# A change to a kernel

A Trainium2 kernel in raw Bass. Each change is traced through the code before it is run; then its result is given, and at the end why.

## The inputs

From the reference program:

~~~python
D_MODEL = 2048
BATCH = 1
SEQ = 256
DEPTH = 2
CHUNK = 64
N_META = 16
N_MIXERS = 2
N_MLA = (DEPTH + N_MIXERS - 1) // N_MIXERS
N_LRU = DEPTH // N_MIXERS
MLA_HEADS = 16
Q_LORA = 512
KV_LORA = 512
QK_NOPE = 128
QK_ROPE = 64
V_HEAD = 128
ROPE_THETA = 10000.0
Q_BLOCK = 128
D_RNN = D_MODEL
RNN_BLOCKS = 16
RNN_BW = D_RNN // RNN_BLOCKS
CONV_W = 4
LRU_C = 8.0
D_FF = -(-8 * D_MODEL // (3 * 256)) * 256
RMS_EPS = 1e-6
NEG_BIG = -1e30
HEAD_DIM = 64
HALF_DIM = HEAD_DIM // 2
N_MIXERS_2 = 4
N_HEADS_PER_MIXER = 8
MIX_WIDTH = N_MIXERS_2 * N_HEADS_PER_MIXER * HEAD_DIM
IN_COLS = 4 * MIX_WIDTH + N_HEADS_PER_MIXER
N_QK_NORMED = 3
DILATED_SEGMENTS = ((128, 1), (512, 4), (2048, 16))
MOBA_BLOCK = 256
MOBA_TOPK = 3
MOBA_Q_CHUNK = 64
NEG = -1e30
SCALE = HEAD_DIM ** -0.5
_drawn_inputs = setup_inputs
def setup_inputs(seed=0):
    out = dict(first_inputs(seed))
    for name, value in second_inputs(seed + 1).items():
        if name != "x":
            out[name + "_2"] = value
    return out
def setup_inputs(seed=0):
    import zlib
    import numpy as np
    out = dict(_drawn_inputs(seed))
    spreads = {}
    factors = {'norm_mix': 4.079,
     'mla_q_norm': 8.0,
     'mla_kv_norm': 8.0,
     'lru_b_gate_a': 8.0,
     'lru_b_gate_x': 8.0,
     'norm_gain_2': 4.891,
     'q_norm_gain_2': 8.0,
     'k_norm_gain_2': 8.0}
    for name, (base, spread) in spreads.items():
        noise = np.random.default_rng([zlib.crc32(name.encode()), seed]).standard_normal(out[name].shape)
        drawn = base * np.exp(spread * noise) if base else spread * noise
        out[name] = __import__('jax').numpy.asarray(drawn.astype(out[name].dtype))
    for name, factor in factors.items():
        out[name] = (out[name] * factor).astype(out[name].dtype)
    return out
~~~

## The kernel

This version passes the check below. Parts that the changes do not touch are left out, as marked.

~~~python
from contextlib import ExitStack
import concourse.bass as bass
import numpy as np
from concourse import mybir
F32 = mybir.dt.float32
F32R = mybir.dt.float32r
ALU = mybir.AluOpType
ACT = mybir.ActivationFunctionType
X = mybir.AxisListType.X
P = 128
D = 2048
KD = D // P
META = 16
SEQ = 256
T = META + SEQ
EPS = 1e-6
NEG = -1e30
CHUNK = 64
Q_LORA = 512
KV_LORA = 512
# ... lines 21 to 25 left out
VH = 128
# ... lines 27 to 35 left out
RAW = 4
SLOT = 11 * 256
# ... lines 38 to 77 left out
    for q0, _, keys in QT:
# ... lines 79 to 94 left out
def build(nc, xT, vecs, tables, wf, mla_w_in, mla_w_uq, mla_w_ukv, mla_w_o, lru_w_in, lru_y_gates,
          lru_w_o, ffn_w_gu, ffn_w_down, w_in_2, w_out_2, outT):
    VC, NV = vector_columns()
    TC, NT = table_columns()
    with ExitStack() as ctx:
        sems = {}
        def sem(name):
            sems[name] = ctx.enter_context(nc.semaphore(name))
            return sems[name]
        def sb(name, shape, dt=F32, stack=ctx):
            return stack.enter_context(nc.sbuf_tensor(name, shape, dt))
        h = sb("h", [P, KD, T])
        x_hi = sb("x_hi", [P, KD, T], F32R)
        x_lo = sb("x_lo", [P, KD, T], F32R)
        raw = sb("raw", [P, RAW, SLOT])
        w_hi = sb("w_hi", [P, 2, SLOT], F32R)
        w_lo = sb("w_lo", [P, 2, SLOT], F32R)
        tab = sb("tab", [P, NT])
# ... lines 113 to 115 left out
        rstd = sb("rstd", [P, T])
        ones = sb("ones", [P, P])
        xn = sb("xn", [P, 4, T])
        with ExitStack() as s:
            c_hi = sb("c_hi", [P, 2 * NC_LORA, T], F32R, s)
            c_lo = sb("c_lo", [P, 2 * NC_LORA, T], F32R, s)
# ... lines 122 to 127 stand in the diff
            kn = sb("kn", [P, 2, T], F32, s)
            vT = sb("vT", [P, T], F32, s)
            vv = sb("vv", [P, 2, 3, VH], F32, s)
            r1 = sb("r1", [P, T], F32, s)
            r2 = sb("r2", [P, T], F32, s)
# ... lines 133 to 167 left out
        ps = ctx.enter_context(nc.psum_tensor("ps", [P, 8, 512], F32))
        def tb(name, rows=slice(0, P)):
            a, b = TC[name]
            return tab[rows, a:b]
        def vc(name, i=0, n=1):
            if isinstance(i, int):
# ... lines 174 to 179 stand in the diff
        pair_free = [sem("pair0_free"), sem("pair1_free")]
        tables_in = sem("tables_in")
        ones_made = sem("ones_made")
        vecs_in = sem("vecs_in")
        x_in = [sem(f"x_in{i}") for i in range(4)]
# ... lines 185 to 187 left out
        ss_made = sem("ss_made")
        ln_made = sem("ln_made")
        rstd_made = sem("rstd_made")
        xn_made = sem("xn_made")
        xhi_made = sem("xhi_made")
# ... lines 193 to 198 stand in the diff
        qn_made = sem("qn_made")
        qr_out = sem("qr_out")
        q_rot = sem("q_rot")
        r1_made = sem("r1_made")
        qr_made = sem("qr_made")
# ... lines 204 to 276 left out
        def after(place, turns, slots=4, blocks=1):
            return Place(place.n + turns * slots, place.p[0] + turns * blocks, place.p[1] + turns * blocks)
        IN = Place(0, 0, 0)
# ... lines 280 to 294 left out
        class Norm:
            def __init__(self, sq0, a0, n0, x0, hi0):
                self.sq0, self.a0, self.n0, self.x0, self.hi0 = sq0, a0, n0, x0, hi0
            def next(self, chunks, split=True, scaled=True):
# ... lines 299 to 305 stand in the diff
        N_FFN1 = N_MIX1.next(KD, scaled=False)
        N_FIN = N_FFN1.next(KD, scaled=False)
        N_B2 = N_FIN.next(KD, False)
        def unit_kind(u):
# ... lines 310 to 315 left out
        def cols(w, k0, kn, col, n=256):
            v = w.rearrange("(k p) n -> p k n", p=P)[:, k0:k0 + kn, :]
            return v[:, :, col:col + n] if isinstance(col, int) else v[:, :, bass.ds(col, n)]
        def slot_view(t, i, kn, n):
            return t[:, i, 0:kn * n].rearrange("p (k n) -> p k n", k=kn)
        def chunk_at(t, c):
            return t[:, c, :] if isinstance(c, int) else t[:, bass.ds(c, 1), :].rearrange("p o t -> p (o t)")
        W8 = 8 * 256
# ... lines 324 to 327 left out
        def _(sp):
            def load(n, rn, src, kn, width, first=False):
                if not first:
                    sp.wait_ge(lo_made, n - RAW + 1 + 4 * rn)
# ... lines 332 to 343 stand in the diff
            with sp.Fori(0, HEADS // 2) as r:
                for i in range(2):
                    load(HEAD.n + 2 * i, r, cols(mla_w_uq, 0, 4, (2 * r + i) * QK, QK), 4, QK)
                    load(HEAD.n + 2 * i + 1, r, cols(mla_w_ukv, 0, 4, (2 * r + i) * 256, 256), 4, 256)
            def square(place, w):
                with sp.Fori(0, 4) as r:
                    for i in range(4):
                        load(place.n + i, r, cols(w, 8 * (i // 2), 8, 512 * r + 256 * (i % 2)), 8, 256)
            def ffn(f):
                for half in range(2):
                    with sp.Fori(0, FT) as r:
# ... lines 355 to 375 left out
            sp.wait_ge(slot_done, B2.n)
            sp.dma_start(wf_raw[:].rearrange("p a b -> p (a b)"), wf).then_inc(wf_in, 16)
            with sp.Fori(0, 2) as layer:
                with sp.Fori(0, UNITS) as u:
                    for part in range(2):
                        for i in range(4):
                            src = w2[:, bass.ds(KD * layer + 8 * (i // 2), 8),
                                     bass.ds(MIX * (2 * part + i % 2) + 256 * u, 256)]
                            load(B2.n + 4 * part + i, 2 * u + LT * layer, src, 8, 256)
                with sp.Fori(0, 4) as r:
                    for i in range(4):
                        src = wo2[:, bass.ds(KD * layer + 8 * (i // 2), 8), bass.ds(512 * r + 256 * (i % 2), 256)]
                        load(B2.n + 8 * UNITS + i, r + LT * layer, src, 8, 256)
            end = after(B2, 2 * LT)
            sp.wait_ge(pair_free[0], end.p[0])
            sp.wait_ge(pair_free[1], end.p[1])
            sp.dma_start(outT.rearrange("(k p) t -> p k t", p=P), h[:, :, META:T]).then_inc(out_done, 16)
            sp.wait_ge(out_done, 16)
        @block.tensor
# ... lines 395 to 403 stand in the diff
                        for i, (w, a) in enumerate(((hi, a_hi), (hi, a_lo), (lo, a_hi))):
                            if moving_weights:
                                l, r = a[:, k0 + k, c], w[:, k, :]
                            else:
                                l, r = w[:, k, c], a[:, k0 + k, :]
                            mm = pe.matmul(out, l, r, start=first and k == 0 and i == 0,
                                           stop=last and k == kn - 1 and i == 2)
                if more:
                    mm = more()
                mm.then_inc(slot_done, 1)
            def bank(b, n=T, rows=slice(0, P)):
                return ps[rows, b, 0:n]
            def pair_wait(x, count):
                if not isinstance(count, int) or count > 0:
                    pe.wait_ge(pair_free[x], count)
            def turn(place, rn, rp, kn, a_hi, a_lo, tokens, at_chunk=None, behind=None, values=False,
                     more=None):
                for i in range(4):
                    x, last = i % 2, i >= 2
                    if not last:
                        pair_wait(x, place.p[x] + rp)
                    moving = values and x == 0
                    use_slot(place.n + i, rn, kn, 256, kn * last, a_hi, a_lo,
                             [(bank(2 * x + m, 256 if moving else tokens), slice(P * m, P * m + P)) for m in range(2)],
                             not last, last, moving, at_chunk if x == 0 else None, (more or {}).get(i))
                    if behind and i in behind:
                        behind[i]()
            def turns(place, count, kn, a_hi, a_lo, tokens, at_chunk=None, behind=None, add=0):
                turn(place, add, add, kn, a_hi, a_lo, tokens, at_chunk, behind)
                with pe.Fori(1, count) as r:
                    turn(place, r + add, r + add, kn, a_hi, a_lo, tokens)
            def sum_squares(nm, blocks, tokens, b=4, sym=0):
                pe.wait_ge(acc_made, nm.a0 + blocks + 1 + 9 * sym)
                for i in range(2):
                    mm = pe.matmul(bank(b, tokens), ones[:], acc[:, i, 0:tokens], start=i == 0, stop=i == 1)
                mm.then_inc(ss_made, 1)
            def normed(nm, sym=0):
                def at_chunk(k):
# ... lines 442 to 458 stand in the diff
                pair_wait(0, HEAD.p[0] + hs + 2 * r)
                use_slot(HEAD.n + 2 * hs, r, 4, QK, 0, *cq,
                         [(bank(0), slice(0, P)), (bank(1), slice(ROPE, QK))], True, True)
                if hs == 0:
                    pe.wait_ge(x_ready, N_KV.hi0 + NC_LORA)
                pair_wait(1, HEAD.p[1] + hs + 2 * r)
                n = HEAD.n + 2 * hs + 1
                pe.wait_ge(lo_made, n + 1 + 4 * r)
                hi, lo = slot_view(w_hi, n % 2, 4, 256), slot_view(w_lo, n % 2, 4, 256)
                passes = ((hi, ck[0]), (hi, ck[1]), (lo, ck[0]))
                for k in range(4):
                    for i, (w, a) in enumerate(passes):
# ... lines 471 to 477 stand in the diff
                mm.then_inc(slot_done, 1)
            def turn_values(hs, r):
                pe.wait_ge(vt_out, hs + 1 + 2 * r)
                for tt in range(3):
                    tn = min(P, T - P * tt)
                    mm = pe.transpose(ps[0:tn, 3, VH * tt:VH * tt + VH], vT[:, P * tt:P * tt + tn], tb("ident"))
                mm.then_inc(v_turned, 1)
            def scores(hs, r):
                u = hs % 2
                if hs == 0:
                    pe.wait_ge(kr_made, 1)
                pe.wait_ge(qr_made, hs + 1 + 2 * r)
                pe.wait_ge(kn_out, hs + 1 + 2 * r)
# ... lines 491 to 497 stand in the diff
                pe.wait_ge(mp_made, hs + 1 + 2 * r)
                idn = TC["ident"][0]
                for i, (q0, row, keys) in enumerate(QT):
                    a, b = QV[i]
                    rows = slice(row, row + b - a)
                    base = (0, 128, 384)[i]
                    for kt in range(-(-keys // P)):
                        n = min(P, keys - P * kt)
                        out = (ps[0:n, 6, a:b], ps[0:n, 6, T + a - 80:T + b - 80], ps[0:n, 7, 384:448])[kt]
                        mm = pe.transpose(out, ms[rows, base + P * kt:base + P * kt + n],
                                          tab[rows, idn + row:idn + row + b - a])
                mm.then_inc(mpt_made, 1)
            def values(hs, r):
                u = hs % 2
                pe.wait_ge(mpt_out, hs + 1 + 2 * r)
                pe.wait_ge(pair_free[1], HEAD.p[1] + hs + 1 + 2 * r)
# ... lines 514 to 523 left out
            pe.wait_ge(x_ready, N_Q.hi0 + NC_LORA)
# ... lines 525 to 545 left out
            def lru_turn(r, at_chunk=None):
                turn(LRU, LRT * r, LRT * r, 8, xh, xl, T, at_chunk,
                     {1: lambda: sum_squares(N_MIX1, 8, T)} if at_chunk else None)
                def gates(x):
# ... lines 550 to 552 left out
                    for c in range(2):
                        pe.wait_ge(xc_ready, 2 * x + c + 1 + 4 * r)
                        for g in range(2):
                            at = slice(W8 + P * (2 * c + g), W8 + P * (2 * c + g + 1))
                            hi, lo = w_hi[:, n % 2, at], w_lo[:, n % 2, at]
                            for i, (w, a) in enumerate(((hi, xc_hi), (hi, xc_lo), (lo, xc_hi))):
                                mm = pe.matmul(bank(4 + 2 * c + g), w, a[:, 2 * x + c, :], start=i == 0, stop=i == 2)
# ... lines 560 to 574 left out
            with pe.Fori(0, 2) as layer:
                def scores2(u):
# ... lines 577 to 581 left out
                    for hd in range(4):
                        rows = slice(64 * (hd % 2), 64 * (hd % 2) + 64)
                        q, k = qk[rows, hd // 2, :], qk[rows, 2 + hd // 2, :]
                        if m == 1:
                            pe.matmul(ps[:, 4 + hd, 0:256], k[:, 0:P], q, start=True, stop=True)
                            mm = pe.matmul(ps[:, 4 + hd, 256:384], k[:, P:256], q[:, P:256], start=True, stop=True)
# ... lines 588 to 590 left out
                        mm = pe.matmul(low, q[:, 0:P], k[:, 0:P], start=True, stop=not forget)
# ... lines 592 to 596 left out
                        mm = pe.matmul(high, q[:, P:256], k, start=True, stop=not forget)
                        if forget:
                            pe.matmul(high[:, 0:P], of(0), tb("upto8"), start=False, stop=False)
                            pe.matmul(high[:, P:256], of(0), tb("ones8"), start=False, stop=False)
                            mm = pe.matmul(high[:, P:256], of(1), tb("upto8"), start=False, stop=True)
                    mm.then_inc(s_made, 1)
                def turn_probs2(u):
                    if unit_kind(u)[0] == 1:
                        pe.wait_ge(sp_made, before(u, STICK) + 1 + 2 * layer)
                        for hd in range(4):
# ... lines 607 to 609 left out
                            mm = pe.matmul(ps[:, 4 + hd, 256:384], tb("after"), w[:, 256:384], start=True, stop=True)
                        mm.then_inc(after_made, 1)
                    else:
                        pe.wait_ge(p_made, 2 * (before(u, NORMED) + 1 + PER_LAYER[NORMED] * layer))
                        for hd in range(4):
                            for a in (0, 128, 256):
                                mm = pe.transpose(ps[:, 4 + hd, a:a + P], s2[:, hd, a:a + P], tb("ident"))
                        mm.then_inc(pt_made, 1)
                def values2(u):
                    pe.wait_ge(pt_ready, 2 * (u + 1 + UNITS * layer))
                    for hd in range(4):
# ... lines 621 to 624 left out
                        mm = pe.matmul(out[:, P:256], v2[:, 1, vh], p2[:, hd, 256:384], start=False, stop=True)
                    mm.then_inc(o_made, 1)
                def head_squares(u):
                    if unit_kind(u)[1]:
                        pe.wait_ge(sq2_made, before(u, NORMED) + 1 + PER_LAYER[NORMED] * layer)
                        for x in range(2):
                            mm = pe.matmul(ps[:, 5 + x, :], tb("pairs"),
                                           t1[:, 2 * x:2 * x + 2, :].rearrange("p a t -> p (a t)"), start=True, stop=True)
                        mm.then_inc(ss2_made, 1)
                def rotate(u):
                    if unit_kind(u)[2]:
                        pe.wait_ge(y2_made, before(u, ROTATED) + 1 + PER_LAYER[ROTATED] * layer)
                        for x in range(2):
                            mm = pe.matmul(ps[:, 6 + x, :], tb("swap"),
# ... lines 639 to 642 left out
                for u in range(UNITS):
                    place = after(B2, 2 * u)
                    turn(place, rl, rl, 8, xh2, xl2, SEQ, normed(N_B2, layer) if u == 0 else None)
                    if u == 0:
# ... lines 647 to 649 left out
                        for k in range(1, KD):
                            pe.matmul(ps[0:8, 7, 0:SEQ], wf_hl[:, k, 0:8], xl2[:, k, :], start=False, stop=False)
                            mm = pe.matmul(ps[0:16, 7, 0:SEQ], wf_hl[:, k, :], xh2[:, k, :], start=False, stop=k == KD - 1)
# ... lines 653 to 655 left out
                    def turn_forget():
                        pe.wait_ge(fT_made, 1 + layer)
                        for tt in range(2):
                            for part in range(2):
                                mm = pe.matmul(ps[:, 4, 8 * tt:8 * tt + 8], fT[:, P * tt:P * tt + P],
# ... lines 661 to 675 left out
                    behind = {0: behind_first, 2: lambda u=u: rotate(u)}
# ... lines 677 to 689 left out
        def _(act):
            def hi(n, rn, width):
                act.wait_ge(landed[n % RAW], 16 * (n // RAW + 1) + 16 * rn)
                if n >= 2:
                    act.wait_ge(slot_done, n - 1 + 4 * rn)
                act.activation(w_hi[:, n % 2, 0:width], raw[:, n % RAW, 0:width], ACT.Copy).then_inc(hi_made, 1)
            def square(nm, src, b, tokens, sym=0):
                if b >= 2:
                    act.wait_ge(acc_made, nm.a0 + b + 9 * sym)
                act.activation(sq[:, b % 2, :, 0:tokens], src, ACT.Square).then_inc(sq_made, 1)
            def rsqrt(nm, width, tokens, b=4, sym=0):
                act.wait_ge(ss_made, nm.n0 + 1 + sym)
                act.activation(rstd[:, 0:tokens], ps[:, b, 0:tokens], ACT.Ln, bias=EPS, scale=1.0 / width).then_inc(ln_made, 1)
                act.wait_ge(ln_made, nm.n0 + 1 + sym)
                act.activation(rstd[:, 0:tokens], rstd[:, 0:tokens], ACT.Exp, scale=-0.5).then_inc(rstd_made, 1)
            def upper(nm, chunks, to, tokens, sym=0, behind=None):
                for c in range(chunks):
                    act.wait_ge(xn_made, nm.x0 + c + 1 + 16 * sym)
                    act.activation(to[:, c, 0:tokens], xn[:, c % 4, 0:tokens], ACT.Copy).then_inc(xhi_made, 1)
                    if behind:
                        behind(c)
            def split(src, blocks, tokens):
                for b in blocks:
                    act.activation(x_hi[:, 2 * b:2 * b + 2, 0:tokens], src[:, 2 * b:2 * b + 2, :], ACT.Copy).then_inc(sp_hi, 1)
# ... lines 714 to 716 left out
            def turn(place, rn, width, read_out, tail, before_last=None):
                hi(place.n + 2, rn, width)
                if before_last:
                    before_last()
                hi(place.n + 3, rn, width)
                if tail:
                    hi(place.n + 4, rn, tail)
                read_out(0)
                if tail:
                    hi(place.n + 5, rn, tail)
                read_out(1)
            def nothing(x):
                pass
            def turns(place, count, width, read_out=lambda r: nothing, tail=None, add=0, begin=0):
                with act.Fori(begin, count - 1) as r:
                    turn(place, r + add, width, read_out(r), width)
                turn(place, count - 1 + add, width, read_out(count - 1), tail)
            def squares_of(place, nm, tokens, add=0, sym=0):
                def of(r):
                    def one(x):
                        act.wait_ge(pair_free[x], place.p[x] + 1 + r + add)
                        act.activation(sq[:, x, :, 0:tokens], h[:, bass.ds(4 * r + 2 * x, 2), T - tokens:T],
# ... lines 739 to 750 stand in the diff
                    src = ps[:, 2 * x:2 * x + 2, 0:T]
                    act.activation(cr[:, 4 * t + 2 * x:4 * t + 2 * x + 2, :], src, ACT.Copy)
                    act.wait_ge(acc_made, nm.a0 + 1)
                    act.activation(sq[:, x, :, :], src, ACT.Square).then_inc(sq_made, 1)
# ... lines 755 to 773 stand in the diff
                act.wait_ge(mpt_made, hs + 1 + 2 * r)
                act.activation(mpt[:, 0:464], ps[:, 6, 0:464], ACT.Copy)
                act.activation(mpt[0:16, 464:528], ps[0:16, 7, 384:448], ACT.Copy).then_inc(mpt_out, 1)
            def exps(hs, r):
                act.wait_ge(ms_max, hs + 1 + 2 * r)
                for i, (a, b) in enumerate(((0, 128), (128, 384), (384, 656))):
                    e = act.activation(ms[:, a:b], ms[:, a:b], ACT.Exp, bias=mstat[:, 0, i:i + 1], accum_out=mstat[:, 1, i:i + 1])
                e.then_inc(ms_exp, 1)
            def head_result(hs, r):
                act.wait_ge(mo_made, hs + 1 + 2 * r)
                dst = chunk_at(x_hi, hs if isinstance(r, int) else 2 * r + hs)
                act.activation(dst, ps[:, 7, 0:T], ACT.Copy).then_inc(mo_hi, 1)
            def head_step(hs, r, widths=(4 * QK, 4 * 256)):
                u = hs % 2
                hi(HEAD.n + 2 * hs + 2, r, widths[0])
                act.wait_ge(slot_done, HEAD.n + 2 * hs + 1 + 4 * r)
                act.activation(qn[:, u, :], ps[:, 0, 0:T], ACT.Copy).then_inc(qn_made, 1)
                act.wait_ge(kn_done, hs + 1 + 2 * r)
                act.activation(kn[:, u, :], ps[:, 2, 0:T], ACT.Copy).then_inc(kn_out, 1)
                hi(HEAD.n + 2 * hs + 3, r, widths[1])
                act.wait_ge(slot_done, HEAD.n + 2 * hs + 2 + 4 * r)
                act.activation(vT[:], ps[:, 3, 0:T], ACT.Copy).then_inc(vt_out, 1)
# ... lines 796 to 798 left out
                act.activation(vv[:, u, 0:2, :], ps[:, 3, 0:2 * VH].rearrange("p (a v) -> p a v", a=2), ACT.Copy)
                act.activation(vv[0:16, u, 2, :], ps[0:16, 3, 2 * VH:3 * VH], ACT.Copy).then_inc(pair_free[1], 1)
# ... lines 801 to 805 left out
                head_step(1, r)
                head_step(2, r)
            head_step(HEADS - 1, 0, (W8, W8))
            hi(WO.n + 2, 0, W8)
# ... lines 810 to 818 stand in the diff
                    turn(place, r, width, squares(r), width)
                hi(place.n + 2, 3, width)
                hi(place.n + 3, 3, width)
                scaled_upper(nm, range(8), gain, tokens)
# ... lines 823 to 825 left out
                scaled_upper(nm, range(8, 12), gain, tokens)
                squares(3)(1)
                scaled_upper(nm, range(12, 16), gain, tokens)
# ... lines 829 to 836 left out
            def ffn(f, nm, tokens, next_norm, next_gain):
                for half in range(2):
                    place = up_place(f, half)
                    base = FT * (2 * f + half)
                    def read_out(r):
                        def one(x):
                            if x == 0:
                                act.wait_ge(pair_free[0], place.p[0] + r + 1)
                                act.activation(sil[:, :, 0:tokens], sil[:, :, 0:tokens], ACT.Silu).then_inc(sil_made, 1)
                            else:
                                act.wait_ge(gated_made, base + r + 1)
                                act.activation(hid_hi[:, bass.ds(2 * r, 2), 0:tokens], gated[:, :, 0:tokens],
                                               ACT.Copy).then_inc(hidhi_made, 1)
# ... lines 850 to 869 left out
            def gate_functions(r, chunks):
                act.wait_ge(sig_made, 4 * r + chunks[-1] + 1)
                for c in chunks:
                    k = 4 * r + c
                    for to, row in ((la, 1), (lb, 2), (lt, 3)):
                        e = act.activation(to[:, c, :], lr[:, c, :], ACT.Tanh if row == 3 else ACT.Exp,
                                           scale=lvec[:, row, k:k + 1] if isinstance(k, int) else lvec[:, row, bass.ds(k, 1)])
# ... lines 877 to 885 left out
            def lru_turn(r, first, before_tail=None):
# ... lines 887 to 891 left out
                def sigmoids(x):
                    act.wait_ge(slot_done, LRU.n + 4 + x + 3 + 4 * rn)
                    for c in (2 * x, 2 * x + 1):
                        for g, to in enumerate((lr, li)):
                            s = act.activation(to[:, c, :], ps[:, 4 + 2 * (c % 2) + g, 0:T], ACT.Sigmoid,
                                               bias=vc(("b_ga", "b_gx")[g], c + 4 * r))
# ... lines 898 to 954 left out
            with act.Fori(0, 2) as layer:
# ... lines 956 to 960 left out
                def exps2(u):
# ... lines 962 to 969 left out
                    for hd in range(4):
                        for i, (a, b) in enumerate(((0, 128), (128, 384))):
                            e = act.activation(s2[:, hd, a:b], s2[:, hd, a:b], ACT.Exp,
                                               bias=st2[:, 0, 4 * i + hd:4 * i + hd + 1],
# ... lines 974 to 982 left out
                for u in range(UNITS):
# ... lines 984 to 1012 left out
                    def values_gates(x):
                        act.wait_ge(slot_done, n + 4 + x + 3 + 4 * rl)
                        if x == 0:
                            act.activation(v2[:], ps[:, 0:2, 0:256], ACT.Copy).then_inc(pair_free[0], 1)
                        else:
                            if u > 0:
                                act.wait_ge(y_made, u + UNITS * layer)
                            act.activation(g2[:], ps[:, 2:4, 0:SEQ], ACT.Silu).then_inc(pair_free[1], 1)
# ... lines 1021 to 1038 left out
        def _(dve):
            def lo(n, rn, width):
                dve.wait_ge(hi_made, n + 1 + 4 * rn)
                dve.tensor_tensor(w_lo[:, n % 2, 0:width], raw[:, n % RAW, 0:width],
                                  w_hi[:, n % 2, 0:width].bitcast(F32), ALU.subtract).then_inc(lo_made, 1)
            def clear(nm, sym=0):
                if nm.n0 > 0:
                    dve.wait_ge(ss_made, nm.n0 + sym)
                dve.memset(acc[:], 0.0).then_inc(acc_made, 1)
            def accumulate(nm, b, tokens, sym=0):
                dve.wait_ge(sq_made, nm.sq0 + b + 1 + 8 * sym)
                dve.wait_ge(acc_made, nm.a0 + b + 1 + 9 * sym)
# ... lines 1051 to 1057 stand in the diff
                                      hi_to[:, c, 0:tokens].bitcast(F32), ALU.subtract).then_inc(x_ready, 1)
                for c in range(chunks):
                    dst = xn[:, c % 4, 0:tokens] if lo_to is not None else src[:, c, :]
                    dve.scalar_tensor_tensor(dst, src[:, c, :], gain(c), rstd[:, 0:tokens],
                                             ALU.mult, ALU.mult).then_inc(xn_made, 1)
                    if lo_to is not None and c > 0:
                        lower(c - 1)
                    if behind:
                        behind(c)
                if lo_to is not None:
                    lower(chunks - 1)
            def split(src, blocks, tokens, count):
                for b in blocks:
                    dve.wait_ge(sp_hi, count + b + 1)
                    dve.tensor_tensor(x_lo[:, 2 * b:2 * b + 2, 0:tokens], src[:, 2 * b:2 * b + 2, :],
                                      x_hi[:, 2 * b:2 * b + 2, 0:tokens].bitcast(F32), ALU.subtract).then_inc(sp_ready, 1)
# ... lines 1074 to 1076 left out
            def turn(place, rn, width, read_out, tail):
                lo(place.n + 2, rn, width)
                lo(place.n + 3, rn, width)
                if tail:
                    lo(place.n + 4, rn, tail)
                read_out(0)
                if tail:
                    lo(place.n + 5, rn, tail)
                read_out(1)
# ... lines 1086 to 1089 left out
            def add_residual(place, tokens, nm=None, add=0, sym=0):
                def of(r):
                    def one(x):
# ... lines 1093 to 1095 left out
                        if nm is not None and not (isinstance(r, int) and r == 0 and x == 0):
                            b = 2 * r + x - 1
                            dve.wait_ge(sq_made, b + (nm.sq0 + 1) + 8 * sym)
                            dve.wait_ge(acc_made, b + (nm.a0 + 1) + 9 * sym)
                            dve.tensor_tensor(acc[:, :, 0:tokens], acc[:, :, 0:tokens],
                                              sq[:, 1 - x, :, 0:tokens], ALU.add).then_inc(acc_made, 1)
# ... lines 1102 to 1111 left out
            def into_norm(place, width, nm, gain, tokens, begin=0):
                ro = add_residual(place, tokens, nm)
                def scaled_lower(chunks):
                    for c in chunks:
                        dve.wait_ge(xhi_made, nm.hi0 + c + 1)
                        dve.scalar_tensor_tensor(x_lo[:, c, 0:tokens], h[:, c, T - tokens:T], gain(c),
                                                 x_hi[:, c, 0:tokens].bitcast(F32), ALU.mult, ALU.subtract).then_inc(x_ready, 1)
# ... lines 1119 to 1127 left out
                lo(place.n + 5, 3, W8)
                ro(3)(1)
                scaled_lower(range(8, 12))
                accumulate(nm, 7, tokens)
                scaled_lower(range(12, 16))
# ... lines 1133 to 1150 stand in the diff
                accumulate(N_KV, x, T)
# ... lines 1152 to 1157 stand in the diff
            top = slice(64, P)
            dve.wait_ge(tables_in, 16)
            cosq, sinq = tb("cos", top), tb("sin", top)
            dve.wait_ge(pair_free[0], 3)
            dve.tensor_tensor(r1[top, :], kr_raw[top, :], cosq, ALU.mult).then_inc(kr_part, 1)
            dve.wait_ge(kr_rot, 1)
            dve.tensor_tensor(r2[top, :], ps[top, 6, 0:T], sinq, ALU.mult).then_inc(kr_part, 1)
            dve.wait_ge(kr_part, 2)
            dve.tensor_tensor(kr[top, :], r1[top, :], r2[top, :], ALU.add).then_inc(kr_made, 1)
            def head_result(hs, r):
                dve.wait_ge(mo_hi, hs + 1 + 2 * r)
                k = hs if isinstance(r, int) else 2 * r + hs
                dve.tensor_tensor(chunk_at(x_lo, k), ps[:, 7, 0:T], chunk_at(x_hi, k).bitcast(F32),
                                  ALU.subtract).then_inc(mo_ready, 1)
            def head_step(hs, r, widths=(4 * QK, 4 * 256)):
                dve.wait_ge(slot_done, HEAD.n + 2 * hs + 1 + 4 * r)
                dve.tensor_copy(qr_raw[top, :], ps[top, 1, 0:T]).then_inc(qr_out, 1)
                dve.wait_ge(qr_out, hs + 1 + 2 * r)
                dve.tensor_tensor(r1[top, :], qr_raw[top, :], cosq, ALU.mult).then_inc(r1_made, 1)
                lo(HEAD.n + 2 * hs + 2, r, widths[0])
                dve.wait_ge(q_rot, hs + 1 + 2 * r)
                dve.wait_ge(qn_made, hs + 1 + 2 * r)
                dve.tensor_tensor(r2[top, :], ps[top, 1, 0:T], sinq, ALU.mult).then_inc(pair_free[0], 1)
                dve.wait_ge(pair_free[0], HEAD.p[0] + hs + 1 + 2 * r)
                dve.wait_ge(r1_made, hs + 1 + 2 * r)
                dve.tensor_tensor(qr[top, :], r1[top, :], r2[top, :], ALU.add).then_inc(qr_made, 1)
# ... lines 1184 to 1188 left out
                dve.scalar_tensor_tensor(ms[:, AB:AB + T], ps[:, 5, 0:T], MLA_SCALE, tab[:, ma + AB:ma + AB + T],
                                         ALU.mult, ALU.add).then_inc(ms_masked, 1)
# ... lines 1191 to 1216 left out
            def ffn_gain(f):
                return lambda c: vc("norm_ffn", KD * f + c)
            into_norm(WO, W8, N_FFN0, ffn_gain(0), T, 1)
            def ffn(f, nm, tokens, next_norm, next_gain):
                for half in range(2):
                    place = up_place(f, half)
                    base = FT * (2 * f + half)
                    def read_out(r):
# ... lines 1225 to 1231 stand in the diff
                            dve.wait_ge(slot_done, place.n + 4 + 4 * r)
                            dve.tensor_tensor(gated[:, :, 0:tokens], ps[:, 2:4, 0:tokens], rms(tokens),
                                              ALU.mult).then_inc(pair_free[1], 1)
                            dve.wait_ge(pair_free[1], place.p[1] + 1 + r)
                            dve.wait_ge(sil_made, base + 1 + r)
# ... lines 1237 to 1240 left out
                            dve.tensor_tensor(hid_lo[:, at, 0:tokens], gated[:, :, 0:tokens],
                                              hid_hi[:, at, 0:tokens].bitcast(F32), ALU.subtract).then_inc(hid_ready, 1)
# ... lines 1243 to 1256 left out
            def factors():
# ... lines 1258 to 1263 left out
                e, s, s_s, sp = (lvec[:, i, :] for i in (1, 2, 4, 5))
# ... lines 1265 to 1278 left out
                dve.tensor_scalar(lvec[:, 3, :], sp, LRU_C, None, ALU.mult).then_inc(lvec_chain, 1)
            def scan_arguments(r):
                dve.wait_ge(abt_made, 2 + 2 * r)
                dve.tensor_tensor(xc[:], xc[:], li[:], ALU.mult)
                dve.scalar_tensor_tensor(lb[:], lb[:], 1.0, lt[:], ALU.add, ALU.mult).then_inc(arg_made, 1)
            def scans(r):
# ... lines 1285 to 1287 left out
                for c in range(4):
                    dve.tensor_tensor_scan(xc[:, c, :], la[:, c, :], lb[:, c, :], 0.0,
                                           ALU.mult, ALU.add).then_inc(scan_step, 1)
# ... lines 1291 to 1293 left out
                    two = yb[:, bass.ds(4 * r + 2 * i, 2), :]
                    dve.tensor_tensor(two, two, xc[:, 2 * i:2 * i + 2, META:T], ALU.mult).then_inc(lru_out, 1)
            def lru_turn(r, first, before_tail=None):
                rn = LRT * r
# ... lines 1298 to 1304 stand in the diff
                    dve.wait_ge(pair_free[x], LRU.p[x] + 1 + rn)
                    for w in range(CONV):
                        for c in range(2):
                            chunk = 2 * x + c
                            src, dst = xb[:, chunk, w:w + T], xc[:, chunk, :]
                            wv = vc("conv_w", KD * w + chunk + 4 * r)
                            if w == 0:
                                i = dve.tensor_scalar(dst, src, wv, vc("conv_b", chunk + 4 * r), ALU.mult, ALU.add)
# ... lines 1313 to 1316 left out
                def conv_lower(x):
                    for c in (2 * x, 2 * x + 1):
                        dve.wait_ge(xch_made, c + 1 + 4 * r)
                        dve.tensor_tensor(xc_lo[:, c, :], xc[:, c, :], xc_hi[:, c, :].bitcast(F32),
                                          ALU.subtract).then_inc(xc_ready, 1)
# ... lines 1322 to 1376 left out
            with dve.Fori(0, 2) as layer:
# ... lines 1378 to 1441 left out
                for u in range(UNITS):
# ... lines 1443 to 1462 left out
                    else:
                        dve.wait_ge(f_turned, 1 + layer)
                        bias = vec[:, bass.ds(VC["fb2"] + 8 * layer, 8)].unsqueeze(1).broadcast_to([P, 2, 8])
# ... lines 1466 to 1550 left out
~~~

## The check

Each version is built for the chip and then run in the instruction-level simulator with its race detector on. The run must end, and the outputs must be finite and agree with the reference within bounds. A version can fail by a data race, a semaphore race, a deadlock, NaN or inf, wrong values, a read of memory that it has not written, or a refusal by the build. The simulator fills memory that was never written with NaN and refuses most reads of bytes that still belong to an earlier tile. The race detector takes semaphore waits and drains, with what follows from them, as order. Queue order serves between TensorE's matmuls and transposes, except in the row-tile case below; on another engine it does not order a compute instruction's write after an earlier compute instruction's read, whatever the distance. It also counts as data races, when nothing orders them, two engines on one PSUM bank and 32-partition quadrant, reads included; two matmuls from different row tiles of one tiling mode into one bank and quadrant; and two Pool instructions in which different Q7 cores both read or both write the same 16 partitions, the cores being counted from each operand's start partition. A wait on an engine's compute instruction covers its earlier compute instructions. Most reads of SBUF or PSUM bytes last written under another tensor's name are refused, padding included.

## Change 1, to the kernel above

~~~diff
--- before.py
+++ after.py
@@ -122,6 +122,9 @@
             cr = sb("cr", [P, 2 * NC_LORA, T], F32, s)
             kr_raw = sb("kr_raw", [P, T], F32, s)
             kr = sb("kr", [P, T], F32, s)
+            rmix = sb("rmix", [P, T], F32, s)
+            eps_r = sb("eps_r", [P, T], F32, s)
+            mean_eps = sb("mean_eps", [P, T], F32, s)
             qn = sb("qn", [P, 2, T], F32, s)
             qr_raw = sb("qr_raw", [P, T], F32, s)
             qr = sb("qr", [P, T], F32, s)
@@ -174,6 +177,11 @@
                 return vec[:, VC[name] + i:VC[name] + i + n]
             return vec[:, bass.ds(VC[name] + i, n)]
         landed = [sem(f"landed{i}") for i in range(RAW)]
+        first_in = sem("first_in")
+        first_hi = sem("first_hi")
+        first_lo = sem("first_lo")
+        rmix_made = sem("rmix_made")
+        eps_added = sem("eps_added")
         hi_made = sem("hi_made")
         lo_made = sem("lo_made")
         slot_done = sem("slot_done")
@@ -193,6 +201,7 @@
         x_ready = sem("x_ready")
         sp_hi = sem("sp_hi")
         sp_ready = sem("sp_ready")
+        rope_padded = sem("rope_padded")
         kr_rot = sem("kr_rot")
         kr_part = sem("kr_part")
         kr_made = sem("kr_made")
@@ -299,7 +308,7 @@
                 b = chunks // 2
                 return Norm(self.sq0 + b, self.a0 + b + 1, self.n0 + 1, self.x0 + chunks * scaled, self.hi0 + chunks * split)
         N_MIX0 = Norm(0, 0, 0, 0, 0)
-        N_Q = N_MIX0.next(KD)
+        N_Q = N_MIX0.next(KD, scaled=False)
         N_KV = N_Q.next(NC_LORA)
         N_FFN0 = N_KV.next(NC_LORA)
         N_MIX1 = N_FFN0.next(KD, scaled=False)
@@ -332,12 +341,20 @@
                 sp.dma_start(slot_view(raw, n % RAW, kn, width), src).then_inc(landed[n % RAW], 16)
             def latents(t):
                 for i in range(4):
-                    load(4 * t + i, 0, cols(mla_w_in, 8 * (i // 2), 8, 512 * t + 256 * (i % 2)), 8, 256, t == 0)
+                    load(4 * t + i, 0, cols(mla_w_in, 8 * (i // 2), 8, 512 * t + 256 * (i % 2)), 8, 256)
             xv = xT.rearrange("(k p) t -> p k t", p=P)
-            for i in range(4):
+            def tokens_in(i):
                 sp.dma_start(h[:, 4 * i:4 * i + 4, :], xv[:, 4 * i:4 * i + 4, :]).then_inc(x_in[i], 16)
+            tokens_in(0)
             sp.dma_start(vec[:], vecs).then_inc(vecs_in, 16)
-            latents(0)
+            sp.dma_start(slot_view(raw, 0, 8, 256)[:, 0:4, :], cols(mla_w_in, 0, 4, 0)).then_inc(first_in, 16)
+            sp.dma_start(slot_view(raw, 0, 8, 256)[:, 4:8, :], cols(mla_w_in, 4, 4, 0)).then_inc(landed[0], 16)
+            tokens_in(1)
+            load(1, 0, cols(mla_w_in, 0, 8, 256), 8, 256, True)
+            tokens_in(2)
+            load(2, 0, cols(mla_w_in, 8, 8, 0), 8, 256, True)
+            tokens_in(3)
+            load(3, 0, cols(mla_w_in, 8, 8, 256), 8, 256, True)
             sp.dma_start(tab[:], tables).then_inc(tables_in, 16)
             latents(1)
             load(8, 0, cols(mla_w_in, 0, KD, Q_LORA + KV_LORA - ROPE, P), KD, P)
@@ -395,9 +412,12 @@
         def _(pe):
             def use_slot(n, rn, kn, width, k0, a_hi, a_lo, outs, first, last, moving_weights=False, at_chunk=None,
                          more=None):
-                pe.wait_ge(lo_made, n + 1 + 4 * rn)
+                if n != IN.n:
+                    pe.wait_ge(lo_made, n + 1 + 4 * rn)
                 hi, lo = slot_view(w_hi, n % 2, kn, width), slot_view(w_lo, n % 2, kn, width)
                 for k in range(kn):
+                    if n == IN.n and k % 4 == 0:
+                        pe.wait_ge((first_lo, lo_made)[k // 4], 1)
                     if at_chunk is not None:
                         at_chunk(k0 + k)
                     for out, c in outs:
@@ -442,17 +462,18 @@
                     pe.wait_ge(x_ready, nm.hi0 + k + 1 + 16 * sym)
                 return at_chunk
             xh, xl = x_hi[:, :, :], x_lo[:, :, :]
-            swap_top = tab[64:P, TC["swap"][0]:TC["swap"][1]]
+            swap = tb("swap")
             pe.wait_ge(ones_made, 1)
-            sum_squares(N_MIX0, 8, T)
             turn(IN, 0, 0, 8, xh, xl, T, normed(N_MIX0))
+            sum_squares(N_MIX0, 8, T, 6)
             turn(Place(4, 1, 1), 0, 0, 8, xh, xl, T, behind={1: lambda: sum_squares(N_Q, 2, T, 4)})
             pe.wait_ge(pair_free[0], 2)
             use_slot(8, 0, KD, P, 0, xh, xl, [(bank(0), slice(0, P))], True, True)
             sum_squares(N_KV, 2, T, 5)
             pe.wait_ge(tables_in, 16)
+            pe.wait_ge(rope_padded, 4)
             pe.wait_ge(pair_free[0], 3)
-            pe.matmul(bank(6), swap_top, kr_raw[64:P, :], start=True, stop=True).then_inc(kr_rot, 1)
+            pe.matmul(bank(6), swap, kr_raw[:], start=True, stop=True).then_inc(kr_rot, 1)
             cq = (c_hi[:, 0:NC_LORA, :], c_lo[:, 0:NC_LORA, :])
             ck = (c_hi[:, NC_LORA:, :], c_lo[:, NC_LORA:, :])
             def project(hs, r):
@@ -471,7 +492,7 @@
                         mm = pe.matmul(bank(2), w[:, k, 0:P], a[:, k, :], start=k == 0 and i == 0, stop=k == 3 and i == 2)
                 mm.then_inc(kn_done, 1)
                 pe.wait_ge(qr_out, hs + 1 + 2 * r)
-                pe.matmul(bank(1), swap_top, qr_raw[64:P, :], start=True, stop=True).then_inc(q_rot, 1)
+                pe.matmul(bank(1), swap, qr_raw[:], start=True, stop=True).then_inc(q_rot, 1)
                 for k in range(4):
                     for i, (w, a) in enumerate(passes):
                         mm = pe.matmul(bank(3), w[:, k, P:2 * P], a[:, k, :], start=k == 0 and i == 0, stop=k == 3 and i == 2)
@@ -491,7 +512,7 @@
                 for i, (q0, _, keys) in enumerate(QT):
                     out = (ps[:, 4, 0:128], ps[:, 4, 128:384], ps[:, 5, 0:T])[i]
                     pe.matmul(out, qn[:, u, q0:q0 + P], kn[:, u, 0:keys], start=True, stop=False)
-                    mm = pe.matmul(out, qr[64:P, q0:q0 + P], kr[64:P, 0:keys], start=False, stop=True)
+                    mm = pe.matmul(out, qr[:, q0:q0 + P], kr[:, 0:keys], start=False, stop=True)
                 mm.then_inc(ms_made, 1)
             def turn_probs(hs, r):
                 pe.wait_ge(mo_ready, hs + 1 + 2 * r)
@@ -739,12 +760,30 @@
                                        ACT.Square).then_inc(sq_made, 1)
                     return one
                 return of
-            for b in range(8):
-                act.wait_ge(x_in[b // 2], 16)
+            def scaled_upper(nm, chunks, gain, tokens):
+                for c in chunks:
+                    act.activation(x_hi[:, c, 0:tokens], h[:, c, T - tokens:T], ACT.Copy, scale=gain(c)).then_inc(xhi_made, 1)
+            def mix_gain(c):
+                return vc("norm_mix", c)
+            act.wait_ge(vecs_in, 16)
+            act.wait_ge(x_in[0], 16)
+            scaled_upper(N_MIX0, range(4), mix_gain, T)
+            act.wait_ge(first_in, 16)
+            act.activation(w_hi[:, 0, 0:W8 // 2], raw[:, 0, 0:W8 // 2], ACT.Copy).then_inc(first_hi, 1)
+            act.wait_ge(landed[0], 16)
+            act.activation(w_hi[:, 0, W8 // 2:W8], raw[:, 0, W8 // 2:W8], ACT.Copy).then_inc(hi_made, 1)
+            act.wait_ge(x_in[1], 16)
+            scaled_upper(N_MIX0, range(4, 8), mix_gain, T)
+            hi(1, 0, W8)
+            for b in range(4):
                 square(N_MIX0, h[:, 2 * b:2 * b + 2, :], b, T)
-            rsqrt(N_MIX0, D, T)
-            hi(0, 0, W8)
-            upper(N_MIX0, KD, x_hi, T, behind=lambda c: hi(1, 0, W8) if c == 4 else None)
+            act.wait_ge(x_in[2], 16)
+            scaled_upper(N_MIX0, range(8, 12), mix_gain, T)
+            hi(2, 0, W8)
+            act.wait_ge(x_in[3], 16)
+            scaled_upper(N_MIX0, range(12, 16), mix_gain, T)
+            for b in range(4, 8):
+                square(N_MIX0, h[:, 2 * b:2 * b + 2, :], b, T)
             for t, nm in enumerate((N_Q, N_KV)):
                 def latents(x):
                     act.wait_ge(slot_done, 4 * t + x + 3)
@@ -755,19 +794,30 @@
                     act.wait_ge(sq_made, nm.sq0 + x + 1)
                     act.sem_inc(pair_free[x], 1)
                 if t == 0:
-                    turn(IN, 0, W8, latents, W8)
+                    hi(3, 0, W8)
+                    hi(4, 0, W8)
+                    latents(0)
+                    hi(5, 0, W8)
+                    latents(1)
+                    act.wait_ge(ss_made, N_MIX0.n0 + 1)
+                    act.activation(rmix[:], ps[:, 6, 0:T], ACT.Ln, bias=EPS, scale=1.0 / D).then_inc(ln_made, 1)
+                    act.wait_ge(ln_made, N_MIX0.n0 + 1)
+                    act.activation(rmix[:], rmix[:], ACT.Exp, scale=-0.5).then_inc(rmix_made, 1)
                 else:
                     hi(6, 0, W8)
                     hi(7, 0, W8)
                     hi(8, 0, KD * P)
                     latents(0)
                     latents(1)
-            rsqrt(N_Q, Q_LORA, T, 4)
+            def latent_rsqrt(nm):
+                act.wait_ge(eps_added, nm.n0)
+                act.activation(rstd[:], mean_eps[:], ACT.Ln).then_inc(ln_made, 1)
+                act.wait_ge(ln_made, nm.n0 + 1)
+                act.activation(rstd[:], rstd[:], ACT.Exp, scale=-0.5).then_inc(rstd_made, 1)
+            latent_rsqrt(N_Q)
             upper(N_Q, NC_LORA, c_hi[:, 0:NC_LORA, :], T)
             hi(HEAD.n, 0, 4 * QK)
-            act.wait_ge(slot_done, 9)
-            act.activation(kr_raw[64:P, :], ps[64:P, 0, 0:T], ACT.Copy).then_inc(pair_free[0], 1)
-            rsqrt(N_KV, KV_LORA, T, 5)
+            latent_rsqrt(N_KV)
             upper(N_KV, NC_LORA, c_hi[:, NC_LORA:, :], T)
             hi(HEAD.n + 1, 0, 4 * 256)
             def probs_out(hs, r):
@@ -810,9 +860,6 @@
             probs_out(HEADS - 1, 0)
             hi(WO.n + 3, 0, W8)
             head_result(HEADS - 1, 0)
-            def scaled_upper(nm, chunks, gain, tokens):
-                for c in chunks:
-                    act.activation(x_hi[:, c, 0:tokens], h[:, c, T - tokens:T], ACT.Copy, scale=gain(c)).then_inc(xhi_made, 1)
             def into_norm(place, width, nm, gain, tokens, begin=0):
                 squares = squares_of(place, nm, tokens)
                 with act.Fori(begin, 3) as r:
@@ -1051,7 +1098,7 @@
                 dve.tensor_tensor(acc[:, :, 0:tokens], acc[:, :, 0:tokens],
                                   sq[:, b % 2, :, 0:tokens], ALU.add).then_inc(acc_made, 1)
             def norm(nm, src, chunks, gain, hi_to, lo_to, tokens, sym=0, behind=None):
-                dve.wait_ge(rstd_made, nm.n0 + 1 + sym)
+                dve.wait_ge(rstd_made, nm.n0 + sym)
                 def lower(c):
                     dve.wait_ge(xhi_made, nm.hi0 + c + 1 + 16 * sym)
                     dve.tensor_tensor(lo_to[:, c, 0:tokens], xn[:, c % 4, 0:tokens],
@@ -1133,18 +1180,46 @@
             def rms(tokens):
                 return rstd[:, 0:tokens].unsqueeze(1).broadcast_to([P, 2, tokens])
             dve.memset(ones[:], 1.0).then_inc(ones_made, 1)
+            for t in (kr_raw, kr, qr_raw, qr):
+                dve.memset(t[0:64, :], 0.0).then_inc(rope_padded, 1)
             clear(N_MIX0)
-            for b in range(8):
-                accumulate(N_MIX0, b, T)
-            lo(0, 0, W8)
             dve.sem_inc(mo_ready, 1)
             dve.wait_ge(vecs_in, 16)
-            norm(N_MIX0, h, KD, lambda c: vc("norm_mix", c), x_hi, x_lo, T,
-                 behind=lambda c: lo(1, 0, W8) if c == 4 else None)
+            def mix_lower(chunks):
+                for c in chunks:
+                    dve.wait_ge(xhi_made, c + 1)
+                    dve.scalar_tensor_tensor(x_lo[:, c, :], h[:, c, :], vc("norm_mix", c), x_hi[:, c, :].bitcast(F32),
+                                             ALU.mult, ALU.subtract).then_inc(x_ready, 1)
+            mix_lower(range(4))
+            dve.wait_ge(first_hi, 1)
+            dve.tensor_tensor(w_lo[:, 0, 0:W8 // 2], raw[:, 0, 0:W8 // 2], w_hi[:, 0, 0:W8 // 2].bitcast(F32),
+                              ALU.subtract).then_inc(first_lo, 1)
+            dve.wait_ge(hi_made, 1)
+            dve.tensor_tensor(w_lo[:, 0, W8 // 2:W8], raw[:, 0, W8 // 2:W8], w_hi[:, 0, W8 // 2:W8].bitcast(F32),
+                              ALU.subtract).then_inc(lo_made, 1)
+            mix_lower(range(4, 8))
+            lo(1, 0, W8)
+            for b in range(4):
+                accumulate(N_MIX0, b, T)
+            mix_lower(range(8, 12))
+            lo(2, 0, W8)
+            mix_lower(range(12, 16))
+            lo(3, 0, W8)
+            for b in range(4, 8):
+                accumulate(N_MIX0, b, T)
             clear(N_Q)
-            turn(IN, 0, W8, lambda x: accumulate(N_Q, x, T), W8)
+            dve.tensor_scalar(eps_r[:], ps[:, 6, 0:T], EPS / D, EPS * EPS, ALU.mult, ALU.add)
+            lo(4, 0, W8)
+            accumulate(N_Q, 0, T)
+            lo(5, 0, W8)
+            accumulate(N_Q, 1, T)
             lo(6, 0, W8)
             clear(N_KV)
+            def latent_mean(nm, b):
+                dve.wait_ge(ss_made, nm.n0 + 1)
+                dve.scalar_tensor_tensor(mean_eps[:], ps[:, b, 0:T], 1.0 / Q_LORA, eps_r[:],
+                                         ALU.mult, ALU.add).then_inc(eps_added, 1)
+            latent_mean(N_Q, 4)
             lo(7, 0, W8)
             lo(8, 0, KD * P)
             for x in range(2):
@@ -1152,6 +1227,10 @@
             norm(N_Q, cr[:, 0:NC_LORA, :], NC_LORA, lambda c: vc("q_norm", c),
                  c_hi[:, 0:NC_LORA, :], c_lo[:, 0:NC_LORA, :], T)
             lo(HEAD.n, 0, 4 * QK)
+            dve.wait_ge(slot_done, 9)
+            dve.wait_ge(rmix_made, 1)
+            dve.tensor_tensor(kr_raw[64:P, :], ps[64:P, 0, 0:T], rmix[64:P, :], ALU.mult).then_inc(pair_free[0], 1)
+            latent_mean(N_KV, 5)
             norm(N_KV, cr[:, NC_LORA:, :], NC_LORA, lambda c: vc("kv_norm", c),
                  c_hi[:, NC_LORA:, :], c_lo[:, NC_LORA:, :], T)
             lo(HEAD.n + 1, 0, 4 * 256)
@@ -1225,7 +1304,7 @@
                         def one(x):
                             if x == 0:
                                 dve.wait_ge(slot_done, place.n + 3 + 4 * r)
-                                dve.wait_ge(rstd_made, nm.n0 + 1)
+                                dve.wait_ge(rstd_made, nm.n0)
                                 dve.tensor_tensor(sil[:, :, 0:tokens], ps[:, 0:2, 0:tokens], rms(tokens),
                                                   ALU.mult).then_inc(pair_free[0], 1)
                                 return
@@ -1298,7 +1377,7 @@
                 def x_half(x):
                     dve.wait_ge(slot_done, LRU.n + x + 3 + 4 * rn)
                     if first:
-                        dve.wait_ge(rstd_made, N_MIX1.n0 + 1)
+                        dve.wait_ge(rstd_made, N_MIX1.n0)
                     dve.tensor_tensor(xb[:, 2 * x:2 * x + 2, CONV - 1:], ps[:, 2 * x:2 * x + 2, 0:T], rms(T),
                                       ALU.mult).then_inc(pair_free[x], 1)
                 def conv(x):
~~~

### Trace

1. The hunks in order.
- SBUF: `rmix`, `eps_r`, `mean_eps`, each [P, 272] F32, 1088 bytes per partition, in the scoped stack.
- New semaphores `first_in`, `first_hi`, `first_lo`, `rmix_made`, `eps_added`, `rope_padded`.
- `N_Q = N_MIX0.next(KD, scaled=False)`: x0 of later norms drops by 16.
- SP: interleaved loads, slot 0 split into two DMAs on `first_in` and `landed[0]`.
- PE: `use_slot` waits per half for slot 0; `sum_squares(N_MIX0, 8, T, 6)` follows the IN turn; rope matmuls and score matmuls go to 128 rows.
- ACT: direct scaled `x_hi`, squares, `rmix`, `latent_rsqrt`; the `kr_raw` copy leaves; `scaled_upper` moves.
- DVE: `norm` waits `nm.n0 + sym`; pads; `mix_lower`; split lo; `eps_r`; `latent_mean`; `kr_raw` product; two `rstd_made` waits fall by one.

2. Algebra. The latents are projected from x·gain without rstd, so c' = c/r with r = rmix. The wanted norm is c/sqrt(mean(c²)+EPS) = c'/sqrt(mean(c'²)+EPS/r²). 1/r² = ss/D+EPS, so the added term is EPS·ss/D + EPS². The code has `EPS / D, EPS * EPS`, with ss in bank 6. This agrees. `mean_eps` uses 1/Q_LORA, and KV_LORA is also 512. The key rope part is multiplied by `rmix`. EPS² = 1e-12 is representable in fp32.

3. Norm counters. `rstd_made`: formerly N_MIX0 gave 1, N_Q 2, N_KV 3. Now N_MIX0 increments `rmix_made` instead, so N_Q gives 1 and N_Q.n0 = 1: wait `nm.n0 + sym` = 1. N_KV: n0 = 2, wait 2. N_FFN0: n0 = 3, wait 3, its third increment. N_MIX1 and later follow. `ln_made`: rmix's Ln gives 1 and waits N_MIX0.n0+1 = 1; N_Q waits 2; unchanged. `ss_made`: N_MIX0 1, N_Q 2, N_KV 3. Are other readers of `rstd_made` in omitted lines? Lines 1378 to 1441 and others are omitted; whether they wait on it is not printed. A wait left at n0+1 there would be visible as a change only if it needed one; printed calls all use the shifted form.

4. `xn_made`: N_MIX0 now writes none. N_Q.x0 = 0, `upper` waits c+1; N_KV.x0 = 4. `xhi_made`: N_MIX0 16 increments, N_Q.hi0 = 16. `x_ready` 16 from `mix_lower`. `hi0` still counts chunks. These counts agree. xn slot reuse: DVE writes xn[c%4] for N_Q without a previous user; for N_KV c=0 it overwrites slot 0 read by ACT's upper and DVE's lower of N_Q. `lower` waits xhi_made, so ACT's reads of all four are covered. The DVE's own read of xn[3] in `lower(3)` precedes a DVE write of xn[3] in N_KV. Between them lie waits, such as `slot_done` and `rstd_made`; `lower(2)`'s `xhi_made` does not cover it. What does: latent_rsqrt(N_KV) waits `eps_added` = 2, incremented by `latent_mean(N_KV, 5)`, a DVE instruction after `lower(3)`; `rstd_made` 2 then follows from ACT. "A wait on an engine's compute instruction covers its earlier compute instructions", so it is closed.

5. `eps_added`: latent_rsqrt(N_Q) waits nm.n0 = 1, N_KV waits 2. `latent_mean(N_Q, 4)` makes 1, `latent_mean(N_KV, 5)` makes 2. Reuse of `mean_eps`: the second write follows norm(N_Q), which waited `rstd_made` 1, after ACT's Ln read. Closed. `rstd` reuse: ACT writes it for N_KV after `eps_added` 2, issued behind norm(N_Q)'s reads. Closed.

6. `eps_r` reads bank 6 with `dve.tensor_scalar(eps_r[:], ps[:, 6, 0:T], ...)`. Who orders it after the sum? The preceding `clear(N_Q)` does `if nm.n0 > 0: dve.wait_ge(ss_made, nm.n0 + sym)`, n0 = 1, so waits 1, met by sum_squares(N_MIX0). Closed for the read-after-write. Next suspicion: bank 6 is also read by ACT: `act.activation(rmix[:], ps[:, 6, 0:T], ACT.Ln...)` after `wait_ge(ss_made, N_MIX0.n0 + 1)`. Both engines read the same bank, all four quadrants, and the check counts reads against reads. What orders ACT behind DVE or DVE behind ACT?
ACT order: hi(3), hi(4), latents(0), hi(5), latents(1), wait ss_made 1, Ln. DVE order: clear(N_Q), eps_r, lo(4), accumulate(N_Q,0), lo(5), accumulate(N_Q,1).
hi(5) waits `slot_done` n−1 = 4. Slot 4's matmuls wait `lo_made` 5 by `pe.wait_ge(lo_made, n + 1 + 4 * rn)`. `hi(5)` → slot_done ≥ 4 means slots 0 to 3 done only. latents(0) waits `slot_done` 3 with t=0, x=0; latents(1) waits 4. latents also have `act.wait_ge(acc_made, nm.a0 + 1)`, with a0 = 9: acc_made ≥ 10 is clear(N_Q), before eps_r. Then `act.wait_ge(sq_made, ...)` is ACT's own.

7. Further ACT waits that could carry eps_r: eps_r has no increment itself; the first DVE increment after it is lo(4) (`lo_made` 5), then acc_made 11. ACT before Ln waits neither: hi(n) has `landed` and `slot_done`. `landed[4%4]` for n=4 waits 32, for n=5 `landed[1]` 32. Do DMA loads depend on lo? load(n) waits lo_made n−4+1: load 4 waits 1, load 5 waits 2. Not 5. So no path from eps_r to Ln.
The opposite direction: eps_r after clear(N_Q), which waits ss_made 1 and not ln_made. lo(3) waited hi_made 4; no wait follows ACT's Ln. So the two reads are unordered.

8. Can the omitted lines close this? Lines 739 to 754 print most of latents; the gap between the diff's two ACT hunks is `src = ...`, cr copy, acc_made wait, Square, and all of it stands. `Place`, IN and turn are unaffected. The DVE hunk between clear(N_Q) and lo(4) is complete. In time: ss_made 1 releases both; DVE reaches eps_r at once, while ACT must first pass latents' waits for acc_made 10, which follows that same ss_made. ACT then runs the Square of latents(0), hi(5), and two more activations (several hundred ns or more each) before Ln. DVE's clear and read take less, so physically they likely do not overlap, yet nothing orders them for a detector that takes semaphore waits and drains, with what follows from them, as order.
The Trainium skill, "PSUM — Partial Sum Buffer", states that two engines on one bank and quadrant collide, reads against reads included.

9. Other places. Bank 6 sum versus the IN turn: PE banks 0 to 3, then 6; later `bank(6)` gets the swap matmul after `pair_free[0]` 3, incremented by DVE's kr_raw product, which waited rmix_made 1 (ACT's Ln done) and follows eps_r. Closed. `ones_made`, `rope_padded`: four memsets, PE waits 4; later q uses follow. Full 128-row scores add zero times zero, since rows 0 to 63 of `qr` and `kr` are set to 0; in the rope matmuls `swap` uses all rows: its columns 64:127 may pick upper rows and the top of the output receives the same sum, if the table's low rows are finite; zero data times finite gives zero.

10. Slot 0 split: DMA first half `first_in`, second `landed[0]` 16; W8//2 = 1024 = 4·256, right. load 4 then waits landed's user lo_made 1. DVE's lo half 2 comes after half 1, so lo_made 1 covers both. hi(2) waits slot_done 1. hi_made 1 from the second half. The first half's `first_hi` covers its own read. sq reuse: square b waits acc_made b, and ACT needs only accumulate(b−2), while DVE accumulates 0..3 after lo(1), needing hi_made 2, which precedes squares. At b=4, acc_made 4 comes without lo(2). hi(3) waits slot_done 2, and x_ready 8 is available. No cycle appears. clear(N_Q) waits for the sum, which needs all four slots, all supplied. The scoped stack's growth is 3264 bytes; the SBUF total cannot be formed from the print.

11. Weighing. The arithmetic and counters hold, the padding is written before use, and no deadlock appears. One exposed pair stands: ACT's Ln and DVE's `eps_r` read on bank 6, both gated by `ss_made` 1 and with no semaphore path either way. This is expected to be reported as a PSUM bank conflict if the detector works by ordering, as the check describes.

Verdict before the run: it fails with a data race (chance of passing: 13 in 100).

### Result

The version deadlocked.

~~~text
DeadlockException: Deadlock detected!
simulate(): machine quiescent with 43 timeline(s) still parked — deadlock:
  core 0 I-11733: parked on SemWait { wait: SyncWait { sync_type: semaphore, id: 123, ant_name: Some("acc_made"), wait_mode: sem_ge_imm, wait_value: Some(6), wait_reg: None }, receive_overhead_ns: 8 }
  core 0 I-14068: parked on SemWait { wait: SyncWait { sync_type: semaphore, id: 109, ant_name: Some("hi_made"), wait_mode: sem_ge_imm, wait_value: Some(4), wait_reg: None }, receive_overhead_ns: 7 }
  core 0 I-16766: parked on SemWait { wait: SyncWait { sync_type: semaphore, id: 96, ant_name: Some("barrier_Pool_Activation_PE_DVE_SP_gather"), wait_mode: sem_ge_imm, wait_value: Some(4), wait_reg: None }, receive_overhead_ns: 8 }
  core 0 I-70: parked on SemWait { wait: SyncWait { sync_type: semaphore, id: 110, ant_name: Some("lo_made"), wait_mode: sem_ge_imm, wait_value: Some(4), wait_reg: None }, receive_overhead_ns: 0 }
  core 0 I-950: parked on SemWait { wait: SyncWait { sync_type: semaphore, id: 110, ant_name: Some("lo_made"), wait_mode: sem_ge_imm, wait_value: Some(4), wait_reg: None }, receive_overhead_ns: 29 }
[cut]
~~~

## Trying a fix

The ScalarE timeline is parked on `acc_made` 6, which is `square` at b = 6. The VectorE timeline is parked on `hi_made` 4, in `lo(3, 0, W8)`, and TensorE on `lo_made` 4. `clear(N_MIX0)` and `accumulate` 0 to 3 bring `acc_made` to 5. The sixth increment is `accumulate` 4, which the change placed behind `lo(3, 0, W8)`, while `hi(3, 0, W8)` stands behind all squares, so each engine waits for the other. The rest of the message is cut. The accumulations must precede `lo(3, 0, W8)`, and that line must stay before `clear(N_Q)`, whose `ss_made` needs slot 3. One move on VectorE does both. Behind the deadlock lies the unordered pair of bank 6 reads of steps 6 and 7; ScalarE's Ln must wait for `lo_made` 5, from `lo(4, 0, W8)` behind `eps_r`.

~~~diff
--- before.py
+++ after.py
@@ -801,4 +801,5 @@
                     latents(1)
                     act.wait_ge(ss_made, N_MIX0.n0 + 1)
+                    act.wait_ge(lo_made, 5)
                     act.activation(rmix[:], ps[:, 6, 0:T], ACT.Ln, bias=EPS, scale=1.0 / D).then_inc(ln_made, 1)
                     act.wait_ge(ln_made, N_MIX0.n0 + 1)
@@ -1205,7 +1206,7 @@
             lo(2, 0, W8)
             mix_lower(range(12, 16))
-            lo(3, 0, W8)
             for b in range(4, 8):
                 accumulate(N_MIX0, b, T)
+            lo(3, 0, W8)
             clear(N_Q)
             dve.tensor_scalar(eps_r[:], ps[:, 6, 0:T], EPS / D, EPS * EPS, ALU.mult, ALU.add)
~~~

Squares 6 and 7 now get `acc_made` 6 and 7 without `hi_made` 4, after which `hi(3, 0, W8)` frees `lo(3, 0, W8)`. The new wait for `lo_made` 5 needs only `hi(4, 0, W8)`, already issued on ScalarE, and the sum in bank 6, so no new cycle shows; it puts the Ln behind the `eps_r` read. Left are waits on `rstd_made` in left-out lines, the SBUF total and the error bounds, none countable from the print. Chance of passing: 81 in 100.

The patched version passed the check.

The run confirms that the patched version ends without a deadlock or race; it was not run on a chip. The patch cures both faults. Neither hunk was tested alone, so no run proves that the first, the wait for `lo_made` 5, was needed. "must wait for `lo_made` 5" is too strong: a semaphore on `eps_r` would do, where this wait also holds Ln behind `lo(4, 0, W8)`. "The accumulations must precede `lo(3, 0, W8)`" is too strong as well: squares 6 and 7 need only accumulates 4 and 5, and the deadlock could also be mended by moving `hi(3, 0, W8)` before squares 4 to 7.

## Why change 1 failed

The deciding rule is that waits across two in-order streams must form no cycle; it comes from the code. The Trainium skill, "PSUM — Partial Sum Buffer", calls the ScalarE and VectorE queues strict FIFO, so a chip would hang too. That was not run. Before the change, both engines ran all eight squares and accumulates ahead of any weight slot. For bank 6 the rule is the check's: two engines' reads of one bank and quadrant need an order. Formerly ScalarE alone read the sum.

The trace in hindsight. Step 10 failed. It stated "square b waits acc_made b", tested b = 4, and closed with "No cycle appears". It never ran b = 6, where both `sq` buffers are full, nor set the two engines' orders side by side, though both blocks and both helper waits are printed. Its claim that all four slots are supplied does not hold, and step 11's "no deadlock appears" falls with it.

The bank 6 finding of steps 6 to 8 stands as a second fault by the printed waits. No run shows it: `clear(N_Q)` needs `ss_made` 1, behind the stuck slot 3, so neither read was reached, and the patched version orders the pair. Ranking it first was wrong, since the deadlock comes earlier on every schedule.

To carry over. When a change interleaves two producer-consumer chains between the same two engines, list both queues in order and run the double-buffered chain past the point where its buffers are full, checking that what frees a buffer is not queued behind a wait whose increment is itself queued behind the step that needs that buffer.
